# A change to a kernel

A Trainium2 kernel in Tile. Each change is traced through the code before it is run; then its result is given, and at the end why.

## The reference

~~~python
import numpy as np
def setup_inputs():
    batch, seq_len, hidden_dim = 8, 1024, 1024
    intermediate_dim = 4 * hidden_dim
    return {
        "x": np.random.randn(batch, seq_len, hidden_dim).astype(np.float32),
        "w1": np.random.randn(hidden_dim, intermediate_dim).astype(np.float32),
        "w2": np.random.randn(intermediate_dim, hidden_dim).astype(np.float32),
    }
def reference(x: np.ndarray, w1: np.ndarray, w2: np.ndarray) -> np.ndarray:
    h = x @ w1
    h = 0.5 * h * (1 + np.tanh(np.sqrt(2 / np.pi) * (h + 0.044715 * h ** 3)))
    return (h @ w2).astype(np.float32)
import numpy as _np_drawn
_drawn = setup_inputs
def setup_inputs():
    _np_drawn.random.seed(129880786)
    return _drawn()
~~~

## The kernel

This version passes the check below.

~~~python
from contextlib import ExitStack
import concourse.bass as bass
import concourse.tile as tile
from concourse import bass_utils, mybir
from concourse.masks import make_identity
from concourse._compat import with_exitstack
F32 = mybir.dt.float32
DT = mybir.dt.float16
GT = mybir.dt.float16
GELU = mybir.ActivationFunctionType.Gelu_apprx_tanh
ADD = mybir.AluOpType.add
SUB = mybir.AluOpType.subtract
P = 128
B_TERMS = {
    1: ("11", SUB, "22"),
    2: ("11", None, None),
    3: ("12", ADD, "22"),
    4: ("21", ADD, "11"),
    5: ("22", None, None),
    6: ("11", ADD, "12"),
    7: ("21", ADD, "22"),
}
A_TERMS = {
    1: ("11", "22"),
    2: ("21", "22"),
    3: ("11", None),
    4: ("22", None),
    5: ("12", "11"),
    6: ("21", "11"),
    7: ("12", "22"),
}
SUMS = (4, 1, 3, 7, 6)
PLAIN = (2, 5)
BLOCKS = ("21", "11", "22", "12")
MADE_INNER = (6, 7)
FROM_2 = (2,)
IN_M1 = ({}, {2: (5, 0), 8: (5, 1)}, {0: (1, 0), 2: (1, 1), 4: (3, 0), 6: (3, 1)})
INNER = MADE_INNER + FROM_2 + (1, 3, 5)
IN_PLACE = (6, 7)
ORDER = (4, 5, 1, 2, 3, 7, 6)
FILL = (
    {(3, 2): 1, (3, 3): 2, (6, 0): 2, (6, 1): 1, (6, 2): 2, (6, 3): 2},
    {(7, 2): 1, (7, 3): 1, (3, 0): 1, (3, 1): 1, (3, 2): 1, (3, 3): 2, (6, 0): 1, (6, 1): 1, (6, 2): 2, (6, 3): 2},
)
W_TERMS = {1: "11", 2: "21", 3: "22"}
W_SUMS = {1: (5, "12", SUB, "11"), 2: (6, "22", SUB, 1), 3: (7, "22", SUB, "12"), 4: (4, "21", SUB, 2)}
S_TERMS = {1: "11", 2: "12", 4: "22"}
S_SUMS = {1: (5, "21", ADD, "22"), 2: (6, 1, SUB, "11"), 3: (7, "11", SUB, "21"), 4: (3, "12", SUB, 2)}
EARLY = ((1, "11"), (1, "21"), (2, "11"), (2, "21"), (6, "11"), (6, "21"))
W_ORDER = (1, 2, 6, 5, 7, 3, 4)
def slots(table):
    return {(int(k[0]), int(k[1])): v.split() for k, v in (row.split(":") for row in table.split(";"))}
FILL_2 = slots("""00:x122 x112 a11 a12 a13 a14 x222 x212 x622 x612 x621 x611
    ;11:x522;13:a21;14:a22;15:a23;16:a24;17:x521
    ;21:u0 u1;23:a31 u2;24:a32;25:a33;26:a34;27:u3 x511
    ;31:x512;32:d11;33:a51;34:a52;35:a53;36:a54;37:d22 d21 d12
    ;51:e11 e22;53:a61 e21;54:a62;55:a63;56:a64;57:e12 x721
    ;61:x722 x711;62:x712 m11;63:a71;64:a72;65:a73 m22;66:a74;67:m21 m12
    ;71:f11 f12;72:f21 f22;73:n5;74:n1;75:n2;76:n7;77:n6""".replace("\n    ", ""))
@with_exitstack
def kernel_body(
    ctx: ExitStack,
    tc: tile.TileContext,
    x: bass.AP,
    w1: bass.AP,
    w2: bass.AP,
    out: bass.AP,
):
    nc = tc.nc
    x2 = x.flatten_outer_dims()
    out2 = out.flatten_outer_dims()
    T, H = x2.shape
    _, I = w1.shape
    _, O = w2.shape
    SB = 1024
    HT = SB // 2
    NSB = T // SB
    KH = H // P // 2
    NI = I // P // 2
    OH = O // 2
    NQ = HT // P
    QC = 4
    QW = QC * P
    HALF = QC * OH // 2
    up = ctx.enter_context(tc.tile_pool(name="up", bufs=26))
    gp = ctx.enter_context(tc.tile_pool(name="gp", bufs=1))
    gcp = ctx.enter_context(tc.tile_pool(name="gcp", bufs=4))
    tp = ctx.enter_context(tc.tile_pool(name="tp", bufs=10))
    consts = ctx.enter_context(tc.tile_pool(name="consts", bufs=1))
    dram = ctx.enter_context(tc.tile_pool(name="dram", bufs=1, space=bass.MemoryType.DRAM))
    xdram = ctx.enter_context(tc.tile_pool(name="xdram", bufs=2, space=bass.MemoryType.DRAM))
    pp = ctx.enter_context(tc.tile_pool(name="pp", bufs=8, space=bass.MemoryType.PSUM))
    w1v = w1.rearrange("(k p) (b i) -> b p k i", p=P, b=2)
    w2v = w2.rearrange("(a c p) (b o) -> b a p c o", a=2, p=P, b=2)
    w1_d = [dram.tile([P, 7, KH * QW], DT, name=f"w1_d{q}") for q in range(NI // QC)]
    raw_d = [dram.tile([P, 4, KH * QW], DT, name=f"raw_d{q}") for q in range(NI // QC)]
    in_d = {m: dram.tile([P, 4, NI // 2, OH // 2], DT, name=f"in_d{m}") for m in INNER}
    w2_d = [dram.tile([P, 7, QC * OH], DT, name=f"w2_d{q}") for q in range(NI // QC)]
    raw2_d = [dram.tile([P, 4, QC * OH], DT, name=f"raw2_d{q}") for q in range(NI // QC)]
    def psum():
        return pp.tile([P, HT], F32, name="ps")
    def temp():
        return tp.tile([P, HT], F32, name="tmp")
    def unit(rows, cols):
        return up.tile([P, rows, cols], DT, name="u")
    def tt(out, in0, in1, op, pin=False):
        i = nc.vector.tensor_tensor(out=out, in0=in0, in1=in1, op=op)
        if pin:
            tc.keep_in_program_order(i)
    def chunks(t):
        return t.rearrange("p o (c n) -> p o c n", c=QC)
    def flat(t):
        return t.rearrange("p a b -> p (a b)")
    def load_in_order(out, in_, **kw):
        return tc.keep_in_program_order(nc.sync.dma_start(out=out, in_=in_, **kw))
    def act_copy(out, in_):
        tc.keep_in_program_order(nc.scalar.copy(out=out, in_=in_))
    def pool_copy(out, in_):
        pool_last[0] = nc.gpsimd.tensor_copy(out=out, in_=in_)
    pool_last = [None]
    def columns(t, c, n=1):
        h, c = divmod(c, 2)
        return t[:, h * KH:(h + 1) * KH, c * P:(c + n) * P]
    gelu_last = [None]
    def cast_in(dst, src, cast, staged=False, view=lambda st: st):
        if staged:
            st = up.tile([P] + list(src.shape[1:]), F32, name="u")
        else:
            st = gcp.tile([P] + list(src.shape[1:]), F32, name="gc")
        load_in_order(st, src)
        cast(out=dst, in_=view(st))
    class MadeQuad:
        def __init__(self, q, first, store):
            self.q, self.first, self.store, self.ops = q, first, store, {}
            self.raw = {f"{a}{b}": unit(2 * KH, 2 * P) for b in (1, 2) for a in (2, 1)}
            for m in PLAIN:
                self.ops[m] = self.raw[B_TERMS[m][0]]
            if not first:
                for b, t in self.raw.items():
                    nc.sync.dma_start(out=flat(t), in_=raw_d[q][:, BLOCKS.index(b), :])
        def load(self):
            for b, t in self.raw.items():
                k0 = (int(b[0]) - 1) * KH
                halves = t.rearrange("p (h k) n -> p k h n", h=2)
                for k in range(0, KH, 2):
                    cast_in(
                        halves[:, k:k + 2],
                        w1v[int(b[1]) - 1, :, k0 + k:k0 + k + 2, self.q * QW:(self.q + 1) * QW],
                        nc.scalar.copy if k else pool_copy,
                        view=lambda st: st.rearrange("p k (h n) -> p k h n", h=2),
                    )
        def load_cols(self, c, n):
            cs = slice(c * P, (c + n) * P)
            kn = 2 * KH // n
            for b in range(2):
                cast = pool_copy if b and c else nc.scalar.copy
                for k in range(2 * KH - kn, -1, -kn):
                    st = gcp.tile([P, kn, n * P], F32, name="gc")
                    load_in_order(st, w1v[b, :, k:k + kn, cs])
                    for a in range(k // KH, (k + kn) // KH):
                        cast(
                            out=columns(self.raw[f"{a + 1}{b + 1}"], c, n),
                            in_=st[:, a * KH - k:(a + 1) * KH - k, :],
                        )
            return c, n
        def sum(self, m, cols=None, pin=False):
            u, op, v = B_TERMS[m]
            if m not in self.ops:
                self.ops[m] = unit(2 * KH, 2 * P)
            out, in0, in1 = (
                t if cols is None else columns(t, *cols)
                for t in (self.ops[m], self.raw[u], self.raw[v])
            )
            tt(out, in0, in1, op, pin or not self.first)
            if self.store:
                self.stored = nc.gpsimd.dma_start(out=w1_d[self.q][:, m - 1, :], in_=flat(self.ops[m]))
        def chunk(self, m, c):
            return columns(self.ops[m], c % QC)
        def keep_raw(self):
            for b, t in self.raw.items():
                load_in_order(raw_d[self.q][:, BLOCKS.index(b), :], flat(t))
    def stored(d, raw, m):
        return raw[:, BLOCKS.index(B_TERMS[m][0]), :] if m in PLAIN else d[:, m - 1, :]
    class StoredHalf:
        def __init__(self, i):
            q, h = divmod(i, 2)
            self.ops = {}
            n = KH * 2 * P
            for k, m in enumerate(ORDER):
                if k % 2 == 0:
                    two = up.tile([P, 2, KH, 2 * P], DT, name="u")
                self.ops[m] = two[:, k % 2]
                nc.sync.dma_start(
                    out=self.ops[m].rearrange("p k n -> p (k n)"),
                    in_=stored(w1_d[q], raw_d[q], m)[:, h * n:(h + 1) * n],
                )
        def chunk(self, m, c):
            return self.ops[m][:, :, c % 2 * P:(c % 2 + 1) * P]
    def load_pieces(m):
        pieces = []
        for q in range(NI // QC):
            pieces.append(unit(2, HALF))
            nc.sync.dma_start(out=flat(pieces[q]), in_=stored(w2_d[q], raw2_d[q], m))
        return pieces
    class XOps(dict):
        def __init__(self, blocks):
            self.blocks = blocks
            self[3], self[4] = blocks["11"], blocks["22"]
        def make(self, *ms, cols=slice(None), pin=False, over=False):
            for m in ms:
                u, v = A_TERMS[m]
                if m not in self:
                    self[m] = self.blocks[u] if over and m in IN_PLACE else unit(KH, HT)
                tt(self[m][:, :, cols], self.blocks[u][:, :, cols], self.blocks[v][:, :, cols], SUB, pin)
    def x_blocks():
        return {b: unit(KH, HT) for b in ("22", "21", "12", "11")}
    def keep_clock(bank, n):
        for _ in range(n):
            tc.keep_in_program_order(
                nc.tensor.matmul(bank, lhsT=idle[:, :P], rhs=idle, start=True, stop=True)
            )
    def x_first():
        identity = consts.tile([P, P], F32, name="identity")
        make_identity(nc, identity)
        idle_bank = psum()
        keep_clock(idle_bank, 7)
        blocks = x_blocks()
        xs = XOps(blocks)
        for a in (1, 0):
            for q in range(NQ):
                r0 = a * HT + q * P
                xn = up.tile([P, 2, HT], F32, name="u")
                load_in_order(flat(xn), x2[r0:r0 + P, :])
                for k in (1, 0):
                    ps = psum()
                    for j in range(KH):
                        nc.tensor.matmul(
                            ps[:, j * P:(j + 1) * P],
                            lhsT=xn[:, k, j * P:(j + 1) * P],
                            rhs=identity,
                            is_transpose=True,
                            start=(j == 0),
                            stop=(j == KH - 1),
                        )
                    nc.scalar.copy(
                        out=blocks[f"{a + 1}{k + 1}"][:, :, q * P:(q + 1) * P],
                        in_=ps.rearrange("p (j t) -> p j t", t=P),
                    )
                keep_clock(idle_bank, 2 if a else (1, 1, 1, 12)[q])
                if a == 0 and q == 1:
                    xs.make(5, 1, 7, 6, cols=slice(0, HT // 2))
            if a:
                xs.make(2)
        return xs
    def x_cast(s, after, rows=range(0, SB, P), xb=None):
        if xb is None:
            xb = xdram.tile([SB, H], DT, name="xb")
        with tc.issue_after(after.ins):
            for q in rows:
                nc.gpsimd.dma_start(out=xb[q:q + P, :], in_=x2[s * SB + q:s * SB + q + P, :])
        return xb
    def x_cast_paced(s, g_chunk, q, xb):
        mark = nc.gpsimd.tensor_copy(out=pace, in_=g_chunk[:, :2])
        return x_cast(s, mark, range(q * P, (q + 2) * P, P), xb)
    def x_transpose(xb, dma, blocks=None, which=range(4)):
        blocks = blocks or x_blocks()
        for b, t in [list(blocks.items())[i] for i in which]:
            a, k = int(b[0]) - 1, int(b[1]) - 1
            for j in range(KH):
                dma(
                    t[:, j, :],
                    xb[a * HT:(a + 1) * HT, (k * KH + j) * P:(k * KH + j + 1) * P],
                    transpose=True,
                )
        return blocks
    def matmul1(xs, sb, quads):
        g = {b: gp.tile([P, NI, HT], GT, name=f"g{b}") for b in ("11", "12", "21", "22")}
        def product(bank, w, m, first, last):
            source, c = w
            ops = source.chunk(m, c)
            for k in range(KH):
                nc.tensor.matmul(
                    bank,
                    lhsT=ops[:, k, :],
                    rhs=xs[m][:, k, :],
                    start=(first and k == 0),
                    stop=(k == KH - 1),
                    skip_group_check=not first,
                )
        def gelu(b, c, src):
            gelu_last[0] = nc.scalar.activation(out=g[b][:, c, :], in_=src, func=GELU)
        late = None
        def finish(c, w, q, s2):
            product(q, w, 6, False, True)
            c22 = temp()
            tt(c22, q, s2, ADD)
            gelu("22", c, c22)
        more, splits = [], []
        xb = [None]
        early = {1: {}, 2: {}, 6: {}}
        blocks = None
        def ahead(q, step):
            if q == NI // QC:
                return
            if step == 0:
                quad = MadeQuad(q, sb == 0, sb == 1)
                quads.append(quad)
                if sb == 0:
                    quad.load()
                    quads[q - 1].keep_raw()
            for m in ((), (4,), (1, 3), (7, 6))[step]:
                quads[q].sum(m)
        if sb == 0:
            quads.append(MadeQuad(0, True, False))
            rest = slice(HT // 2, HT)
            xs.make(5, cols=rest)
            cs = quads[0].load_cols(0, 1)
            quads[0].sum(4, cs)
            for m in (1, 3, 7, 6):
                if m != 3:
                    xs.make(m, cols=rest)
                quads[0].sum(m, cs)
            for c, n in ((1, 1), (2, 2)):
                more.append(quads[0].load_cols(c, n))
        for c in range(NI):
            q, j = divmod(c, QC)
            if sb > 1:
                if c % 2 == 0:
                    quads += [StoredHalf(i) for i in range(len(quads), min(c // 2 + 3, NI // 2))]
                w = quads[c // 2], c
            else:
                if j == 0:
                    ahead(q + 1, 0)
                w = quads[q], c
            pb, qb = psum(), psum()
            product(pb, w, 4, True, False)
            v = temp()
            nc.scalar.copy(out=v, in_=pb)
            product(qb, w, 5, True, False)
            u = temp()
            tt(u, v, qb, SUB)
            if late is not None:
                finish(*late)
            rb = psum()
            product(rb, w, 1, True, False)
            s = temp()
            tt(s, u, rb, ADD)
            if sb == 0 and c < 2:
                for m in SUMS:
                    quads[0].sum(m, more[c], True)
            product(pb, w, 2, False, True)
            gelu("21", c, pb)
            s2 = temp()
            tt(s2, s, pb, SUB)
            product(qb, w, 3, False, False)
            gelu("12", c, qb)
            product(rb, w, 7, False, True)
            c11 = temp()
            tt(c11, u, rb, ADD)
            gelu("11", c, c11)
            late = (c, w, qb, s2)
            if sb < 2 and j:
                ahead(q + 1, j)
            if sb < 3:
                if c in IN_M1[sb]:
                    splits += split_in_m1(*IN_M1[sb][c])
                while splits and sb == 2:
                    splits.pop(0)()
                if c in (5, 6, 7, 8, 11, 12, 13, 14) and sb == 1:
                    splits.pop(0)()
            if 1 < sb < NSB - 1:
                if c in (1, 3, 5, 7):
                    xb[0] = x_cast_paced(sb + 1, g["12"][:, c, :], c - 1, xb[0])
                if c == 9:
                    blocks = x_blocks()
                if c > 8 and c % 2:
                    x_transpose(xb[0], load_in_order, blocks, range((c - 9) // 2, (c - 7) // 2))
            if sb > 1 and c >= NI - len(EARLY):
                m, b = EARLY[c - NI + len(EARLY)]
                gu, gv = (inner_block(g[t], b) for t in A_TERMS[m])
                early[m][b] = gu if m in IN_PLACE else unit(NI // 2, HT // 2)
                nc.gpsimd.tensor_tensor(out=early[m][b], in0=gu, in1=gv, op=SUB)
        finish(*late)
        return g, early, None if blocks is None else XOps(blocks)
    def store(sb, b, q, src, **kw):
        r0 = sb * SB + (int(b[0]) - 1) * HT + q * P
        o0 = (int(b[1]) - 1) * OH
        return nc.gpsimd.dma_start(out=out2[r0:r0 + P, o0:o0 + OH], in_=src, **kw)
    def store_quarter(sb, o, b, src):
        r0 = sb * SB + (int(o[0]) - 1) * HT + (int(b[0]) - 1) * HT // 2
        o0 = (int(o[1]) - 1) * OH + (int(b[1]) - 1) * OH // 2
        rows = out2[r0:r0 + HT // 2, o0:o0 + OH // 2].rearrange("(i p) n -> p i n", p=P)
        return nc.sync.dma_start(out=rows, in_=src)
    def store_rows(sb, o, a, src, **kw):
        r0 = sb * SB + (int(o[0]) - 1) * HT + a * HT // 2
        o0 = (int(o[1]) - 1) * OH
        rows = out2[r0:r0 + HT // 2, o0:o0 + OH].rearrange("(i p) n -> p i n", p=P)
        return nc.gpsimd.dma_start(out=rows, in_=src, **kw)
    def matmul2_made(sb, g, keep_w1, xb):
        raw = {b: [] for b in BLOCKS}
        sums = {}
        def late_copy(out, in_):
            with tc.issue_after(gelu_last[0].ins):
                nc.scalar.copy(out=out, in_=in_)
        def bring(bs, cast, staged):
            for q in range(NI // QC):
                for b in bs:
                    t = unit(2, HALF)
                    raw[b].append(t)
                    if sb:
                        load_in_order(flat(t), raw2_d[q][:, BLOCKS.index(b), :])
                        continue
                    for j in range(0, QC, 2):
                        c = q * QC + j
                        cast_in(
                            chunks(t)[:, :, j:j + 2, :],
                            w2v[int(b[1]) - 1, int(b[0]) - 1, :, c:c + 2, :],
                            cast,
                            staged,
                            view=lambda st: st.rearrange("p c (o n) -> p o c n", o=2),
                        )
                if q == 0 and keep_w1 is not None and "11" in bs:
                    keep_w1()
        def keep(bs):
            if sb == 0:
                for b in bs:
                    for q in range(NI // QC):
                        load_in_order(raw2_d[q][:, BLOCKS.index(b), :], flat(raw[b][q]))
        def start(m, over=None):
            sums[m] = raw[over] if over else [unit(2, HALF) for _ in range(NI // QC)]
        def add(m, q):
            u, op, v = B_TERMS[m]
            t = sums[m][q]
            tt(t, raw[u][q], raw[v][q], op, m != 4)
            if sb:
                n = HALF if m in MADE_INNER and q < 2 else 2 * HALF
                nc.gpsimd.dma_start(out=w2_d[q][:, m - 1, :n], in_=flat(t)[:, :n])
        def pieces(m):
            return raw[B_TERMS[m][0]] if m in PLAIN else sums[m]
        def copy_out(b, q, ps):
            c = temp()
            nc.scalar.copy(out=c, in_=ps)
            return store(sb, b, q, c), c
        u, c21, at = {}, {}, {}
        d = halves()[1]
        pb, qb, rb = [], [], []
        bring(("11", "21"), pool_copy, False)
        start(4)
        for q in range(NI // QC):
            add(4, q)
        def out21(q):
            at[q], c21[q] = copy_out("21", q, pb[q])
        def minus5(q):
            tt(u[q], u[q], qb[q], SUB, True)
            tt(d[q], u[q], c21[q], SUB, True)
        def plus1(q):
            tt(d[q], d[q], rb[q], ADD, True)
        def out11(q):
            tt(u[q], u[q], rb[q], ADD, True)
            store(sb, "11", q, u[q])
        def out12(q):
            copy_out("12", q, qb[q])
        def out22(q):
            tt(d[q], d[q], qb[q], ADD, True)
            at["last"] = store(sb, "22", q, d[q])
        steps = []
        for m, banks, first, sum_m, over, post in (
            (2, pb, False, None, None, out21),
            (5, qb, True, 1, None, minus5),
            (1, rb, True, 7, "21", plus1),
            (7, rb, False, 3, "22", out11),
            (3, qb, False, 6, "11", out12),
            (6, qb, False, None, None, out22),
        ):
            steps += [(m, q, banks, first, sum_m, over, post) for q in range(NQ)]
        ops = {}
        def prepare(i):
            if i >= len(steps):
                return
            m, q, banks, first, sum_m, over, _ = steps[i]
            if sum_m is not None:
                if q == 0:
                    start(sum_m, over)
                add(sum_m, q)
            ops[i] = operand2(g, m, q, True)
        fill = [lambda m=m: xs.make(m, pin=True, over=True) for m in (5, 1, 2, 7, 6)]
        if sb:
            fill = split_jobs(7, lambda: sums[7]) + fill + split_jobs(6, lambda: sums[6])
        else:
            fill += [lambda m=m: quad.sum(m) for m in SUMS]
        for i in range(2):
            prepare(i)
        if sb:
            for m in FROM_2:
                for job in split_jobs(m, lambda: pieces(m)):
                    job()
        for q, ps in product2(g, 4, pieces(4), pb, True, True):
            u[q] = temp()
            nc.vector.tensor_copy(out=u[q], in_=ps)
        bring(("22",), late_copy, True)
        bring(("12",), late_copy, True)
        keep(("21", "22", "11", "12"))
        for i, (m, q, banks, first, _, _, post) in enumerate(steps):
            prepare(i + 2)
            if first:
                banks.append(psum())
            matmuls2(banks[q], ops[i], pieces(m), first)
            post(q)
            if (m, q) == (2, 1) and sb == 0:
                xb = x_cast(sb + 1, at[1])
            if (m, q) == (5, NQ - 1):
                xs = XOps(x_transpose(xb, load_in_order))
            if (m, q) == (3, 1) and sb == 0:
                quad = MadeQuad(0, False, True)
            if (m, q) == (6, 0) and sb:
                quad = StoredHalf(0)
            for _ in range(FILL[sb].get((m, q), 0)):
                fill.pop(0)()
        while fill:
            fill.pop(0)()
        return xs, [quad]
    def split_jobs(m, pieces):
        t = {}
        def operand(v, h):
            if isinstance(v, int):
                return t[v][:, h * QC:(h + 1) * QC, :]
            k, b = int(v[0]) - 1, int(v[1]) - 1
            return chunks(pieces()[2 * k + h])[:, b]
        def make(n):
            _, u, op, v = W_SUMS[n]
            t[n] = unit(NI // 2, OH // 2)
            for h in range(2):
                tt(t[n][:, h * QC:(h + 1) * QC, :], operand(u, h), operand(v, h), op, True)
            nc.gpsimd.dma_start(out=in_d[m][:, n - 1], in_=t[n])
        return [lambda n=n: make(n) for n in W_SUMS]
    def split_in_m1(m, h):
        raw, t = [], {}
        pool, name = (gcp, "gc") if m == 5 else (up, "u")
        for k in range(2):
            raw.append(pool.tile([P, 2, HALF], DT, name=name))
            q = 2 * k + h
            nc.sync.dma_start(out=flat(raw[k]), in_=stored(w2_d[q], raw2_d[q], m))
        def make(n):
            _, u, op, v = W_SUMS[n]
            if n % 2:
                t["two"] = pool.tile([P, 2, HALF], DT, name=name)
            t[n] = t["two"][:, (n + 1) % 2]
            in0, in1 = (
                t[b] if isinstance(b, int) else raw[int(b[0]) - 1][:, int(b[1]) - 1] for b in (u, v)
            )
            if m == 5:
                tt(t[n], in0, in1, op, True)
            else:
                nc.gpsimd.tensor_tensor(out=t[n], in0=in0, in1=in1, op=op)
            nc.gpsimd.dma_start(
                out=in_d[m][:, n - 1, h * QC:(h + 1) * QC, :].rearrange("p c n -> p (c n)"), in_=t[n]
            )
        return [lambda n=n: make(n) for n in W_SUMS]
    def inner_block(t, b):
        a, k = int(b[0]) - 1, int(b[1]) - 1
        return t[:, k * NI // 2:(k + 1) * NI // 2, a * HT // 2:(a + 1) * HT // 2]
    def quarter(acc, b):
        a, o = int(b[0]) - 1, int(b[1]) - 1
        return acc[a][:, :, o * OH // 2:(o + 1) * OH // 2]
    def pair(t):
        return t.rearrange("p (i n) -> p i n", i=2)
    class Inner:
        def __init__(self, m, g, rows=lambda a, t: None, part=lambda b, t: None, base=None, x=()):
            self.m, self.rows, self.part, self.base = m, rows, part, base
            self.u, self.v = (None if b is None else g[b] for b in A_TERMS[m])
            self.x, self.s, self.y = dict(x), {}, {}
            if self.v is None:
                self.x = {b: inner_block(self.u, b) for b in BLOCKS}
        def load(self):
            for j in W_ORDER:
                self.y[j] = unit(NI // 2, OH // 2)
                if j not in W_TERMS:
                    n = next(n for n in W_SUMS if W_SUMS[n][0] == j)
                    nc.sync.dma_start(out=self.y[j], in_=in_d[self.m][:, n - 1])
                else:
                    self.load_raw(j)
        def load_raw(self, j):
            k, b = (int(d) - 1 for d in W_TERMS[j])
            for h in range(2):
                d = stored(w2_d[2 * k + h], raw2_d[2 * k + h], self.m)
                nc.sync.dma_start(
                    out=self.y[j][:, h * QC:(h + 1) * QC, :].rearrange("p c n -> p (c n)"),
                    in_=d[:, b * HALF:(b + 1) * HALF],
                )
        def make_x(self, b):
            self.x[b] = inner_block(self.u, b) if self.m in IN_PLACE else unit(NI // 2, HT // 2)
            tt(self.x[b], inner_block(self.u, b), inner_block(self.v, b), SUB, True)
        def make(self, n):
            j, u, op, v = S_SUMS[n]
            self.s[n] = gcp.tile([P, NI // 2, HT // 2], GT, name="gc")
            in0, in1 = (self.s[t] if isinstance(t, int) else self.x[t] for t in (u, v))
            tt(self.s[n], in0, in1, op, True)
        def multiply(self, j, bank, first):
            t = self.x[S_TERMS[j]] if j in S_TERMS else next(
                self.s[n] for n in S_SUMS if S_SUMS[n][0] == j
            )
            for i in range(2):
                for c in range(NI // 2):
                    tc.keep_in_program_order(nc.tensor.matmul(
                        bank[:, i * OH // 2:(i + 1) * OH // 2],
                        lhsT=t[:, c, i * P:(i + 1) * P],
                        rhs=self.y[j][:, c, :],
                        start=(first and i == 0 and c == 0),
                        stop=(c == NI // 2 - 1),
                        skip_group_check=not first or i > 0,
                    ))
        def steps(self, into):
            a, b, c = psum(), psum(), psum()
            for n, (j, bank, first, out, adds) in enumerate((
                (1, a, True, "11", ()),
                (2, b, True, None, ("11",)),
                (6, a, False, "12", ()),
                (5, c, True, None, ("12",)),
                (7, a, False, "22", (("22", c),)),
                (3, b, True, None, ("12",)),
                (4, a, False, "21", ()),
            ), 1):
                self.multiply(j, bank, first)
                if out is not None:
                    t = quarter(into, out)
                    if self.base is None:
                        act_copy(t, pair(bank))
                    else:
                        tt(t, quarter(self.base, out), pair(bank), ADD, True)
                for o in adds:
                    o, ps = o if isinstance(o, tuple) else (o, bank)
                    t = quarter(into, o)
                    tt(t, t, pair(ps), ADD, True)
                for o, at in (("11", 2), ("22", 5), ("12", 6), ("21", 7)):
                    if n == at:
                        self.part(o, quarter(into, o))
                if n > 5:
                    self.rows(n - 6, into[n - 6])
                yield n
    def operand2(g, m, q, pin=False):
        u, v = A_TERMS[m]
        cols = slice(q * P, (q + 1) * P)
        if v is None:
            return g[u][:, :, cols]
        a = gcp.tile([P, NI, P], GT, name="gc")
        tt(a, g[u][:, :, cols], g[v][:, :, cols], SUB, pin)
        return a
    def matmuls2(bank, a, pieces, first, cs=range(NI), pin=False):
        for c in cs:
            i = nc.tensor.matmul(
                pair(bank),
                lhsT=a[:, c, :],
                rhs=chunks(pieces[c // QC])[:, :, c % QC, :],
                start=(first and c == 0),
                stop=(c == NI - 1),
                skip_group_check=not first,
            )
            if pin:
                tc.keep_in_program_order(i)
    def product2(g, m, pieces, banks, first, by_chunk=False):
        if first:
            banks.extend(psum() for _ in range(NQ))
        if by_chunk:
            for c0 in range(0, NI, QC):
                for q in range(NQ):
                    matmuls2(banks[q], operand2(g, m, q), pieces, first, range(c0, c0 + QC))
                    if c0 + QC == NI:
                        yield q, banks[q]
            return
        for q in range(NQ):
            matmuls2(banks[q], operand2(g, m, q), pieces, first)
            yield q, banks[q]
    def half():
        return up.tile([P, 2, OH], F32, name="u")
    def halves():
        tiles = [half(), half()]
        return tiles, [tiles[q // 2][:, q % 2, :] for q in range(NQ)]
    def matmul2(sb, g, early, nxt):
        end = sb == NSB - 1
        u2, u = halves()
        into = {}
        def out(o, **kw):
            return lambda a, t: store_rows(sb, o, a, t, **kw)
        products = {
            1: Inner(1, g, x=early[1]),
            2: Inner(2, g, out("21", accum_op=ADD), x=early[2]),
            3: Inner(3, g),
            5: Inner(5, g),
            6: Inner(6, g, out("22", accum_op=ADD), x=early[6]),
        }
        if end:
            products[7] = Inner(7, g, part=lambda b, t: store_quarter(sb, "11", b, t), base=u2)
        else:
            products[7] = Inner(7, g, out("11", accum_op=ADD))
        def post4(q, ps):
            act_copy(u[q], ps)
            store(sb, "21", q, u[q])
        def add(o, m, b, op):
            t = quarter(o, b)
            tt(t, t, quarter(into[m], b), op, True)
        def run(key):
            for job in FILL_2.get(key, ()):
                kind, b = job[0], job[1:]
                m, i, a = int(b[0]), b[1:], int(b[0]) - 1
                if kind == "x" and i not in products[m].x:
                    products[m].make_x(i)
                elif kind == "a":
                    products[m].make(int(i))
                elif kind == "u":
                    tt(u[m], u[m], into[1][m // 2][:, m % 2, :], ADD, True)
                elif kind == "d":
                    add(into[1], 2, b, SUB)
                elif kind == "e":
                    add(into[1], 3, b, ADD)
                    if b in ("21", "12"):
                        store_rows(sb, "22", a, into[1][a])
                elif kind == "m":
                    add(u2, 5, b, SUB)
                    if b in ("21", "12") and not end:
                        store_rows(sb, "11", a, u2[a])
                elif kind == "f":
                    add(into[3], 5, b, ADD)
                    if b in ("22", "12"):
                        store_rows(sb, "12", a, into[3][a])
                elif kind == "n" and nxt is not None:
                    nxt.make(m, pin=True, over=True)
        def claim():
            t = half()
            act_copy(t[:, 0, :1], warm)
            return t
        order = (4, 1, 2, 3, 5, 6, 7)
        pieces = load_pieces(4)
        run((0, 0))
        for m, after in zip(order, order[1:] + (None,)):
            if m in products:
                into[m] = [claim(), claim()]
            if after is not None:
                products[after].load()
            if m in products:
                for n in products[m].steps(into[m]):
                    run((m, n))
                continue
            for q in range(NQ):
                ps = psum()
                matmuls2(ps, operand2(g, m, q), pieces, True, pin=True)
                post4(q, ps)
    idle = consts.tile([P, HT], DT, name="idle")
    nc.vector.memset(idle, 0.0)
    warm = consts.tile([P, 1], F32, name="warm")
    pace = consts.tile([P, 2], DT, name="pace")
    nc.vector.memset(warm, 0.0)
    nc.scalar.activation(out=warm, in_=warm, func=GELU)
    xs, quads = x_first(), []
    for sb in range(NSB):
        g, early, nxt = matmul1(xs, sb, quads)
        if sb < 2:
            xb = x_cast(sb + 1, quads[2].stored) if sb else None
            xs, quads = matmul2_made(sb, g, None if sb else quads[-1].keep_raw, xb)
            continue
        matmul2(sb, g, early, nxt)
        if nxt is not None:
            xs, quads = nxt, [StoredHalf(0)]
_INS = ['x', 'w1', 'w2']
_OUTS = [((8, 1024, 1024), 'float32')]
def kernel(**inputs):
    import numpy as _np
    import concourse.bacc as _bacc
    import concourse.tile as _tile
    from concourse import mybir as _mybir
    from concourse.bass_utils import run_bass_kernel_spmd as _run
    nc = _bacc.Bacc("TRN2", target_bir_lowering=False, num_devices=1)
    arrays, args = {}, []
    for name in _INS:
        a = _np.ascontiguousarray(inputs[name])
        if a.dtype.kind in "iu":
            a = a.astype(_np.int64)
        arrays[f"in_{name}_dram"] = a
        args.append(nc.dram_tensor(f"in_{name}_dram", a.shape, _mybir.dt.from_np(a.dtype), kind="ExternalInput").ap())
    for i, (shape, dtype) in enumerate(_OUTS):
        dt = _mybir.dt.from_np(_np.dtype(dtype))
        args.append(nc.dram_tensor(f"out_{i}_dram", shape, dt, kind="ExternalOutput").ap())
    with _tile.TileContext(nc) as tc:
        kernel_body(tc, *args)
    r = _run(nc, [arrays], core_ids=[0])
    got = tuple(r.results[0][f"out_{i}_dram"] for i in range(len(_OUTS)))
    return got[0]
~~~

## The check

Each version is built for the chip and then run in the instruction-level simulator with its race detector on. The run must end, and the outputs must be finite and agree with the reference within bounds. A version can fail by a data race, a semaphore race, a deadlock, NaN or inf, wrong values, a read of memory that it has not written, or a refusal by the build. The simulator fills memory that was never written with NaN and refuses most reads of bytes that still belong to an earlier tile. Tile gives a tile its slot at its first write; tiles of one tag take their slots in the order in which the code first writes them, while other ready work may be reordered; a deadlock over slots is found when the kernel is built.

## Change 1, to the kernel above

~~~diff
--- before.py
+++ after.py
@@ -33,9 +33,9 @@
 PLAIN = (2, 5)
 BLOCKS = ("21", "11", "22", "12")
 MADE_INNER = (6, 7)
-FROM_2 = (2,)
-IN_M1 = ({}, {2: (5, 0), 8: (5, 1)}, {0: (1, 0), 2: (1, 1), 4: (3, 0), 6: (3, 1)})
-INNER = MADE_INNER + FROM_2 + (1, 3, 5)
+FROM_2 = (4,)
+IN_M1 = ({}, {1: (5, 0), 5: (5, 1), 8: (2, 0), 11: (2, 1)}, {0: (1, 0), 2: (1, 1), 4: (3, 0), 6: (3, 1)})
+INNER = (1, 2, 3, 4, 5, 6, 7)
 IN_PLACE = (6, 7)
 ORDER = (4, 5, 1, 2, 3, 7, 6)
 FILL = (
@@ -50,12 +50,13 @@
 W_ORDER = (1, 2, 6, 5, 7, 3, 4)
 def slots(table):
     return {(int(k[0]), int(k[1])): v.split() for k, v in (row.split(":") for row in table.split(";"))}
-FILL_2 = slots("""00:x122 x112 a11 a12 a13 a14 x222 x212 x622 x612 x621 x611
-    ;11:x522;13:a21;14:a22;15:a23;16:a24;17:x521
-    ;21:u0 u1;23:a31 u2;24:a32;25:a33;26:a34;27:u3 x511
-    ;31:x512;32:d11;33:a51;34:a52;35:a53;36:a54;37:d22 d21 d12
-    ;51:e11 e22;53:a61 e21;54:a62;55:a63;56:a64;57:e12 x721
-    ;61:x722 x711;62:x712 m11;63:a71;64:a72;65:a73 m22;66:a74;67:m21 m12
+FILL_2 = slots("""00:a41 a42 x122 x112
+    ;42:a44;43:a11;44:a12;45:a13;46:a14;47:x222
+    ;11:x212;13:a21;14:a22;15:a23;16:a24;17:x622
+    ;21:u11 u12;22:x612;23:a31 u21;24:a32;25:a33;26:a34;27:u22 x522
+    ;31:x521 x511;32:x512;33:a51;34:a52;35:a53;36:a54;37:d11 d22
+    ;51:d21 d12;52:e11;53:a61 e22;54:a62 e21;55:a63;56:a64 e12;57:x721
+    ;61:x722;62:x711;63:a71 x712;64:a72;65:a73 m11;66:a74 m22;67:m21 m12
     ;71:f11 f12;72:f21 f22;73:n5;74:n1;75:n2;76:n7;77:n6""".replace("\n    ", ""))
 @with_exitstack
 def kernel_body(
@@ -196,12 +197,6 @@
                 )
         def chunk(self, m, c):
             return self.ops[m][:, :, c % 2 * P:(c % 2 + 1) * P]
-    def load_pieces(m):
-        pieces = []
-        for q in range(NI // QC):
-            pieces.append(unit(2, HALF))
-            nc.sync.dma_start(out=flat(pieces[q]), in_=stored(w2_d[q], raw2_d[q], m))
-        return pieces
     class XOps(dict):
         def __init__(self, blocks):
             self.blocks = blocks
@@ -354,6 +349,8 @@
             tt(s2, s, pb, SUB)
             product(qb, w, 3, False, False)
             gelu("12", c, qb)
+            if c == NI - 1:
+                finish(c, w, qb, s2)
             product(rb, w, 7, False, True)
             c11 = temp()
             tt(c11, u, rb, ADD)
@@ -366,7 +363,7 @@
                     splits += split_in_m1(*IN_M1[sb][c])
                 while splits and sb == 2:
                     splits.pop(0)()
-                if c in (5, 6, 7, 8, 11, 12, 13, 14) and sb == 1:
+                for _ in range(2 if sb == 1 and c > 2 and c % 3 < 2 and splits else 0):
                     splits.pop(0)()
             if 1 < sb < NSB - 1:
                 if c in (1, 3, 5, 7):
@@ -380,7 +377,10 @@
                 gu, gv = (inner_block(g[t], b) for t in A_TERMS[m])
                 early[m][b] = gu if m in IN_PLACE else unit(NI // 2, HT // 2)
                 nc.gpsimd.tensor_tensor(out=early[m][b], in0=gu, in1=gv, op=SUB)
-        finish(*late)
+            if sb > 1 and c == NI - 2:
+                early[4] = gcp.tile([P, NI // 2, HT // 2], GT, name="gc")
+                u, v = (inner_block(g["22"], b) for b in ("11", "21"))
+                nc.gpsimd.tensor_tensor(out=early[4], in0=u, in1=v, op=SUB)
         return g, early, None if blocks is None else XOps(blocks)
     def store(sb, b, q, src, **kw):
         r0 = sb * SB + (int(b[0]) - 1) * HT + q * P
@@ -535,7 +535,7 @@
         return [lambda n=n: make(n) for n in W_SUMS]
     def split_in_m1(m, h):
         raw, t = [], {}
-        pool, name = (gcp, "gc") if m == 5 else (up, "u")
+        pool, name = (gcp, "gc") if m in (2, 5) else (up, "u")
         for k in range(2):
             raw.append(pool.tile([P, 2, HALF], DT, name=name))
             q = 2 * k + h
@@ -548,7 +548,7 @@
             in0, in1 = (
                 t[b] if isinstance(b, int) else raw[int(b[0]) - 1][:, int(b[1]) - 1] for b in (u, v)
             )
-            if m == 5:
+            if m in (2, 5):
                 tt(t[n], in0, in1, op, True)
             else:
                 nc.gpsimd.tensor_tensor(out=t[n], in0=in0, in1=in1, op=op)
@@ -677,24 +677,22 @@
         return tiles, [tiles[q // 2][:, q % 2, :] for q in range(NQ)]
     def matmul2(sb, g, early, nxt):
         end = sb == NSB - 1
-        u2, u = halves()
         into = {}
         def out(o, **kw):
             return lambda a, t: store_rows(sb, o, a, t, **kw)
         products = {
+            4: Inner(4, g, out("21")),
             1: Inner(1, g, x=early[1]),
             2: Inner(2, g, out("21", accum_op=ADD), x=early[2]),
             3: Inner(3, g),
             5: Inner(5, g),
             6: Inner(6, g, out("22", accum_op=ADD), x=early[6]),
         }
+        products[4].s[3] = early[4]
         if end:
-            products[7] = Inner(7, g, part=lambda b, t: store_quarter(sb, "11", b, t), base=u2)
+            products[7] = Inner(7, g, part=lambda b, t: store_quarter(sb, "11", b, t))
         else:
             products[7] = Inner(7, g, out("11", accum_op=ADD))
-        def post4(q, ps):
-            act_copy(u[q], ps)
-            store(sb, "21", q, u[q])
         def add(o, m, b, op):
             t = quarter(o, b)
             tt(t, t, quarter(into[m], b), op, True)
@@ -707,7 +705,7 @@
                 elif kind == "a":
                     products[m].make(int(i))
                 elif kind == "u":
-                    tt(u[m], u[m], into[1][m // 2][:, m % 2, :], ADD, True)
+                    add(into[4], 1, b, ADD)
                 elif kind == "d":
                     add(into[1], 2, b, SUB)
                 elif kind == "e":
@@ -715,9 +713,9 @@
                     if b in ("21", "12"):
                         store_rows(sb, "22", a, into[1][a])
                 elif kind == "m":
-                    add(u2, 5, b, SUB)
+                    add(into[4], 5, b, SUB)
                     if b in ("21", "12") and not end:
-                        store_rows(sb, "11", a, u2[a])
+                        store_rows(sb, "11", a, into[4][a])
                 elif kind == "f":
                     add(into[3], 5, b, ADD)
                     if b in ("22", "12"):
@@ -729,21 +727,16 @@
             act_copy(t[:, 0, :1], warm)
             return t
         order = (4, 1, 2, 3, 5, 6, 7)
-        pieces = load_pieces(4)
+        products[4].load()
         run((0, 0))
         for m, after in zip(order, order[1:] + (None,)):
-            if m in products:
-                into[m] = [claim(), claim()]
+            into[m] = [claim(), claim()]
             if after is not None:
                 products[after].load()
-            if m in products:
-                for n in products[m].steps(into[m]):
-                    run((m, n))
-                continue
-            for q in range(NQ):
-                ps = psum()
-                matmuls2(ps, operand2(g, m, q), pieces, True, pin=True)
-                post4(q, ps)
+            if m == 7 and end:
+                products[7].base = into[4]
+            for n in products[m].steps(into[m]):
+                run((m, n))
     idle = consts.tile([P, HT], DT, name="idle")
     nc.vector.memset(idle, 0.0)
     warm = consts.tile([P, 1], F32, name="warm")
~~~

### Trace

1. The diff, hunk by hunk.
- `FROM_2`, `IN_M1`, `INNER`: the inner B sums of product 2 move to `matmul1` at sb=1, those of product 4 go to `matmul2_made`, and `in_d[4]` is added.
- `FILL_2`: new job table; `u` jobs now name quarters.
- `load_pieces` is removed.
- `matmul1`: `finish` of c=15 moves before product 7, and the trailing `finish(*late)` is dropped.
- Split pops: two jobs on certain c.
- New `early[4]`, tag "gc", written by GpSimd at c=14.
- `split_in_m1`: m=2 uses "gc" and VectorE, like m=5.
- `matmul2`: product 4 becomes an `Inner`; `into[4]` replaces `u2`/`u`; `base` is set late.

2. Shapes: KH=4, NI=16, HT=512, OH=512, HALF=1024. A "gc" tile is 8*256*2 = 4096 B and a "u" tile is 4096 B, as before. No pool or buffer count changes, so SBUF does not grow. `in_d[4]` is DRAM.

3. Is any chunk finished twice or never? At c=15, `finish(*late)` closes c=14, then `finish(c, w, qb, s2)` closes c=15. `s2` was written just above, and product 3 into `qb` precedes it. `late` is set again afterwards but nothing calls it after the loop. `gelu("12", c, qb)` reads `qb` before product 6 adds to it, in program order, so Tile's dependency holds. Each chunk is finished once.

4. Split jobs at sb=1. Four jobs are pushed at each of c=1, 5, 8, 11. Pops need c>2, c%3<2: c=3,4 take the first four, 6,7 the second, 9,10 the third, 12,13 the fourth; c=15 finds the list empty. Counts are even, so no pop on an empty list. Each split uses two raw tiles plus two "two" tiles: exactly 4 gc slots. The next split's raw loads wait for jobs already emitted and, for the other pair, stores already emitted. No wait points forward.

5. Who writes the source for m=2? `stored(w2_d[q], raw2_d[q], m)` takes block "11" of `raw2_d`, written by `keep(("21", "22", "11", "12"))` at sb=0. It is written before sb=1, and `in_d[2]` is filled before sb=2 reads it.

6. `FROM_2 = (4,)`: `pieces(4)` returns `sums[4]`, since 4 is not in `PLAIN`. `start(4)` and `add(4, q)` for q=0..3 come before the jobs. They allocate four "u" tiles, the same number as for m=2 before. For `load_raw` of product 4, `w2_d[q][:, 3, :]` gets the full 2*HALF at sb=1, since 4 is not in `MADE_INNER`. Both sources are written.

7. `early[4]`: is it s3? `S_SUMS[3]` is (7, "11", SUB, "21"), and the code subtracts blocks "11" and "21" of `g["22"]`. Both have k=0, chunks 0..7, finished by c=8, before c=14. Rebinding `u, v` harms nothing: c=15 rewrites both before use. The operands are SBUF fp16, legal on GpSimd. `a41`, `a42` make s1, s2 and `a44` reads s2 at (4,2). Step order j = 1,2,6,5,7,3,4 uses s2 at 3, s1 at 4, s3 at 5, s4 at 6, all made.

8. gc slots in product 4: s3, s1, s2, s4 fill all four. `a11` at (4,3) may take s2's slot after step 3; were it to take s3's, VectorE would wait for step 5 on TensorE. Step 5 writes bank a, which needs the ScalarE copy of step 3, and no VectorE instruction behind `a11`. `a12`..`a14` then follow the releases of steps 4, 5, 6. No cycle.

9. X blocks and in-place writes. Product 1 has 11, 21 early and 22, 12 at (0,0), before `a11`. `x222` (4,7) and `x212` (1,1) read g21 before `x622` (1,7) and `x612` (2,2) overwrite those blocks; the early 6 blocks came after the early 2 blocks. `x522`, `x521`, `x511`, `x512` read g12 by (3,2), before `x721` at (5,7). `a51` at (3,3) has its 21 and 22; `a71` at (6,3) has 21 (5,7) and 22 (6,1); `a72` has 11 at (6,2); `a74` has 12 at (6,3). Every read is of the intended version.

10. "u" slots, 26, worst case with `nxt`. At the start: early 4, next blocks 4, y4 7, x122 and x112 2, `into[4]` 2, y1 7 = 26, exactly full with no overflow.
After product 4 the block x1_21 is free (read last by `a13`). Live: x1 3, early2 2, next 4, `into[4]` 2, y1 7 = 18; `x222` 19; `into[1]` 21; y2 28; `x212` 29. So `x212` needs three releases: step 1 frees y and x11, step 2 frees y and x12. Does step 2 need VectorE work behind `x212`? It multiplies the made x12 and the loaded y into fresh bank b. It does not.

11. Product 3 is tighter: next 4, into 6, y3 7, `x522` 1, `into[3]` 2, y5 7 = 27, then `x521`, `x511` reach 29, `x512` 30. Releases come one y per step. `x511` waits for step 3 (bank a, needing only the step 1 ScalarE copy) and `x512` for step 4 (bank c, first use, with `a31` made). Step 6 restarts bank b and needs the step 2 addition, which sits behind `x511`; that waits only for step 3. No cycle.
Product 5: next 4, into 8, y5 7, x5 3 = 22, `into[5]` 24, y6 31. The five missing slots come from y5 and x5 releases and from `into[2]` after `d21 d12`. No VectorE first write stands behind them there.

12. Claim of `into[4]` on ScalarE at the start of `matmul2`: could it block the last gelus? It needs slots freed by `matmul1` products, and it takes its "u" slots after `x122` and `x112`, which the code writes first and which read what the last gelus ("11" and "22" at c=15) write, so those gelus precede it. PSUM: three banks a product, six for two adjacent ones, within eight.

13. Values. `rows` of product 4 stores M4 to "21" at steps 6 and 7, when row 0 and then row 1 are complete (12 at step 6, 21 at step 7). Product 2 then accumulates there in DRAM. `u11 u12` at (2,1), `u21`, `u22` add M1 before `d11` (3,7) alters `into[1]`. The `d` jobs end at (5,1), `e` starts at (5,2); `e21` stores row 1 after `e22`, `e12` row 0 after `e11`. `m` finishes at (6,7) with M4+M1-M5, then M7 is accumulated, or added through `base` when `end`. `steps` reads `self.base` after `products[7].base = into[4]`. `f` gives M3+M5. All four output blocks hold the right sums.

14. Overwriting `into[4]` by `u` while its "21" store is running: a write after a read of the same tile, which Tile orders. Accuracy: product 4 gains one fp16 inner level, as out22's products already have, so out11 becomes similar to out22. The bound is not printed.

15. Forecast: no fault found. The riskiest accesses are the pinned `x212`, `x511` and `x512`, which wait for slots; these close through `S_TERMS` and the step tuple, where the freeing multiplies use banks free of later VectorE work. Residual doubt is the exactly full 26 slots and the tolerance. The version should pass.

Verdict before the run: it passes the check (chance of passing: 84 in 100).

### Result

The version passed the check.

## Why change 1 passed

A near version deadlocked:

~~~text
DeadlockException: Deadlock detected!
Tile gc_2262 (needed by I-2263, InstDMACopy from kernel.py::542) is waiting for a slot of tag 'gc' (without tag= or offset=, a tile's tag is its name) of pool 'gcp' (bufs=4); all of that tag's slots are held by gc_2090, gc_2092, gc_2200, gc_2260.
If the tiles on a line above must be live at the same time, raise bufs= for their tag or give some of them another tag.
  line 775, in kernel: with _tile.TileContext(nc) as tc:
~~~

From that version to this one:

~~~diff
--- before.py
+++ after.py
@@ -35,5 +35,5 @@
 MADE_INNER = (6, 7)
 FROM_2 = (4,)
-IN_M1 = ({}, {1: (5, 0), 4: (5, 1), 7: (2, 0), 10: (2, 1)}, {0: (1, 0), 2: (1, 1), 4: (3, 0), 6: (3, 1)})
+IN_M1 = ({}, {1: (5, 0), 5: (5, 1), 8: (2, 0), 11: (2, 1)}, {0: (1, 0), 2: (1, 1), 4: (3, 0), 6: (3, 1)})
 INNER = (1, 2, 3, 4, 5, 6, 7)
 IN_PLACE = (6, 7)
~~~

The place that separates the two versions is tag "gc" at sb=1, where `bufs=4`. One split claims two raw tiles, then one "two" tile at job n=1 and another at n=3. That is four tiles, exactly all the slots. In the loop the `IN_M1` push stands before the pops, so a push in an iteration that still owes jobs puts its raw loads ahead of them.

The passing table `{1: (5, 0), 5: (5, 1), 8: (2, 0), 11: (2, 1)}` pushes at 5, 8 and 11. The pops fall at 3, 4; 6, 7; 9, 10; 12, 13, so each split has made all four jobs before the next one claims a slot.

The near version pushed at 4. Only n=1 and n=2 had been popped, at c=3, so two raw tiles and one "two" tile were held. The new split's first raw tile took the fourth slot and its second found none. Jobs n=3 and n=4, which read the old raw tiles and `t[2]`, come later in the code. The message agrees: four holders, a DMA waiting. Likely `gc_2090` and `gc_2092` are the old raw tiles, `gc_2200` the "two" tile, `gc_2260` and `gc_2262` the new raw tiles. The rule, tiles of one tag being first written in code order, comes from the check's text; the message shows the effect.

On a chip. No chip run of this version is shown, and a pass in the simulator leaves that open.

The trace in hindsight. The forecast was right. Step 4 decided it: it listed the pushes and pops, counted "exactly 4 gc slots" and closed with "No wait points forward", which is what the near version violates. The final step named `x212`, `x511` and `x512` as riskiest; the near run shows that the "gc" timing of step 4, not named there, has no iteration to spare at the second push. The slot counts in steps 10 and 11 recount to 26, 29, 30 and 31 as written. The pass settles the doubts left about the full "u" slots, about the claim in step 12, and about the tolerance in step 14, whose bound is not printed. It settles these for the check only.

To carry over. When split work shares a tag whose slots one batch fills, list for each iteration the new claims and the jobs still owed, in code order. A batch must not claim slots ahead of the previous batch's remaining jobs when only those jobs can free the slots and they must still first write a tile of the same tag.
